# A change to a kernel

A Trainium2 kernel in raw Bass. Each change is traced through the code before it is run; then its result is given, and at the end why.

## The inputs

From the reference program:

~~~python
D_MODEL = 1024
BATCH = 1
SEQ = 1024
DEPTH = 1
N_META = 16
SSM_WIDTH = D_MODEL // 2
SSM_GROUP = 16
SSM_GROUPS = SSM_WIDTH // SSM_GROUP
SSM_STATE = 64
MLSTM_WIDTH = D_MODEL // 2
MLSTM_HEADS = 4
MLSTM_HEAD_DIM = MLSTM_WIDTH // MLSTM_HEADS
MLSTM_CHUNK = 64
QK_CONV = 4
FFN_DIM = 2816
FFN_CONV = 3
NORM_EPS = 1e-6
PAD_LOG_INPUT_GATE = -1e4
IN_WIDTHS = (SSM_WIDTH, MLSTM_WIDTH, MLSTM_WIDTH, MLSTM_WIDTH, MLSTM_WIDTH, MLSTM_HEADS, MLSTM_HEADS, D_MODEL, D_MODEL)
IN_SPLITS = tuple(int(s) for s in np.cumsum(IN_WIDTHS)[:-1])
N_IN = int(sum(IN_WIDTHS))
HEAD_DIM = 64
D_MIX = D_MODEL
RWKV_WIDTH = D_MIX // 2
ATTN_WIDTH = D_MIX - RWKV_WIDTH
RWKV_HEADS = RWKV_WIDTH // HEAD_DIM
ATTN_HEADS = ATTN_WIDTH // HEAD_DIM
W_LORA = max(32, int(round(1.8 * RWKV_WIDTH ** 0.5 / 32)) * 32)
A_LORA = max(32, int(round(1.8 * RWKV_WIDTH ** 0.5 / 32)) * 32)
G_LORA = max(32, int(round(0.6 * RWKV_WIDTH ** 0.8 / 32)) * 32)
ATTN_COLS = 3 * ATTN_WIDTH
def setup_inputs(seed=0):
    out = dict(first_inputs(seed))
    for name, value in second_inputs(seed + 1).items():
        if name != "x":
            out[name + "_2"] = value
    return out
def setup_inputs(seed=0):
    import zlib
    import numpy as np
    out = dict(_drawn_inputs(seed))
    spreads = {}
    factors = {}
    for name, (base, spread) in spreads.items():
        noise = np.random.default_rng([zlib.crc32(name.encode()), seed]).standard_normal(out[name].shape)
        drawn = base * np.exp(spread * noise) if base else spread * noise
        out[name] = jnp.asarray(drawn.astype(out[name].dtype))
    for name, factor in factors.items():
        out[name] = (out[name] * factor).astype(out[name].dtype)
    return out
~~~

## The kernel

This version passes the check below. Parts that the changes do not touch are left out, as marked.

~~~python
from contextlib import ExitStack
import numpy as np
import concourse.bass as bass
from concourse import mybir
F = mybir.dt.float32
R = mybir.dt.float32r
ALU = mybir.AluOpType
ACT = mybir.ActivationFunctionType
AX_X = mybir.AxisListType.X
MUL, ADD, SUB, MAX, MIN = ALU.mult, ALU.add, ALU.subtract, ALU.max, ALU.min
T1 = 1040
CH1 = [(0, 264), (264, 264), (528, 512)]
T2 = 1024
# ... lines 14 to 21 left out
TWO_PI_HI = 6.28125
TWO_PI_LO = 0.0019353071795864769
# ... lines 24 to 29 stand in the diff
    for name, n in (("g_mix_pre", 8), ("g_mix_post", 8), ("wqk", 32), ("bqk", 8), ("bgate", 1), ("g_head", 4),
                    ("ssm_d", 4), ("g_ffn_pre", 8), ("g_ffn_post", 8), ("fconv", 66), ("fcb", 22),
                    ("mix_norm", 8), ("smix", 14), ("w0", 4), ("a0", 4), ("k_k", 4), ("k_a", 4), ("r_k", 4),
# ... lines 33 to 38 left out
END = "end of all"
class Signal:
    def __init__(self, sem):
        self.sem, self.n, self.at, self.total = sem, 0, {}, 0
# ... lines 43 to 48 left out
class Issued:
    def __init__(self, ins):
        self.ins = ins
    def then_inc(self, sig, event=None, by=1):
        sig.n += by
        if event is not None and not sig.total:
            sig.at[event] = sig.n
        if self.ins is not None:
            self.ins.then_inc(sig.sem, by)
        return sig.n
class Lane:
    def __init__(self, eng):
        self.eng, self.seen, self.tile, self.bg, self.rate = eng, {}, 0, [], 1
        self.hold, self.u_done, self.fine, self.due = True, 0, 0, 0.0
    def wait_ge(self, sig, event):
        v = sig.value(event)
        if v > self.seen.get(sig, 0):
            self.seen[sig] = v
            if self.eng is not None:
                self.eng.wait_ge(sig.sem, v)
    def after(self, sig):
        self.wait_ge(sig, sig.n)
# ... lines 71 to 82 left out
    def drain(self):
        while self.bg:
            self.step()
    def mm(self, out, a, b, start, stop, skip=False):
        e = self.eng
        if e is None:
            return Issued(None)
        if skip:
            return Issued(e.matmul(out, a, b, start=start, stop=stop, skip_group_check=True))
        return Issued(e.matmul(out, a, b, start=start, stop=stop))
    def tp(self, out, src, ident):
        return Issued(self.eng and self.eng.transpose(out, src, ident))
    def act(self, out, src, func, bias=None, scale=None, acc=None):
        kw = {}
        if bias is not None:
            kw["bias"] = bias
        if scale is not None:
            kw["scale"] = scale
        if acc is not None:
            kw["accum_out"] = acc
        return Issued(self.eng and self.eng.activation(out, src, func, **kw))
# ... lines 104 to 114 left out
    def cp(self, out, src):
        return Issued(self.eng and self.eng.activation(out, src, ACT.Copy))
    def tt(self, out, a, b, op):
        return Issued(self.eng and self.eng.tensor_tensor(out, a, b, op))
# ... lines 119 to 130 left out
    def vcopy(self, out, src):
        return Issued(self.eng and self.eng.tensor_copy(out, src))
# ... lines 133 to 140 left out
    def dma(self, out, src):
        return Issued(self.eng and self.eng.dma_start(out, src))
# ... lines 143 to 146 left out
class Banks:
    def __init__(self, tensors):
        self.t, self.n, self.order, self.read, self.of = tensors, 0, {}, {}, {}
    def take(self, P, group):
        n, old = self.n, self.order.get(self.n - len(self.t))
        self.n += 1
        self.order[n], self.of[group] = group, self.t[n % len(self.t)]
        if old in self.read:
            P.wait_ge(*self.read[old])
        return self.of[group]
    def __getitem__(self, group):
        return self.of.get(group, self.t[0])
    def done(self, group, sig, event):
        self.read[group] = (sig, event)
class Kernel:
    pass
class Split:
    def __init__(self, hi, lo, border):
        self.h, self.l, self.border = hi, lo, border
    def cut(self, t, k, c0, cn):
        n = c0 >= self.border
        return t[n][:, k, c0 - n * self.border:c0 - n * self.border + cn]
    def hi(self, k, c0, cn):
        return self.cut(self.h, k, c0, cn)
    def lo(self, k, c0, cn):
        return self.cut(self.l, k, c0, cn)
# ... lines 173 to 179 left out
def load_weight(D, K, i):
    if i < len(K.plan):
        _, src, kt = K.plan[i]
# ... lines 183 to 185 left out
        D.dma(K.raws[i % 2][:, 0:kt * 128], src).then_inc(K.raw[i % 2], ("in", i), by=16)
def split_act(A, K, i):
    if i < len(K.plan):
        kt = K.plan[i][2]
# ... lines 190 to 192 left out
        A.cp(K.his[i % 3][:, 0:kt * 128], K.raws[i % 2][:, 0:kt * 128]).then_inc(K.w.act, ("hi", i))
# ... lines 194 to 199 left out
def next_tile(L, K, ahead):
    i = L.tile
    L.tile += 1
# ... lines 203 to 209 stand in the diff
    wh, wl = shape(K.his[i % 3]), shape(K.los[i % 3])
# ... lines 211 to 217 stand in the diff
            x, y = X.hi(k, c0, cn), X.lo(k, c0, cn)
            P.mm(b[:, 0:cn], wh[:, k, :], x, k == 0, False)
            P.mm(b[:, 0:cn], wh[:, k, :], y, False, False)
            op = P.mm(b[:, 0:cn], wl[:, k, :], x, False, k == kt - 1)
            if k < kt - 1 and turns_at(cn, k):
                P.slots(1)
        op.then_inc(S.pe, (name, m, c))
        K.used[i] = (S.pe, (name, m, c))
        P.slots(1)
        if not P.fine:
            P.tick()
# ... lines 229 to 232 left out
class Temps:
    def __init__(self, tiles):
        self.t, self.n, self.read = tiles, {}, {}
    def take(self, L, user, writer):
        n = self.n.get(L, 0)
        self.n[L] = n + 1
        old = self.read.get((n - len(self.t)))
        if writer and old:
            for sig, event in old:
                L.wait_ge(sig, event)
        return n, self.t[n % len(self.t)]
    def done(self, n, *events):
        self.read[n] = events
def normalise_dve(V, K, S, H, rs, c, c0, cn, gname, tmp):
    for k in range(8):
        n, b = tmp.take(V, k, True)
        V.stt(b[:, 0:cn], H[:, k, c0:c0 + cn], K.vec(gname, k), rs[:, c0:c0 + cn], MUL, MUL).then_inc(S.dve, ("y", c, k))
# ... lines 250 to 265 left out
def normalised(P, S):
    def ready(k, c):
# ... lines 268 to 276 left out
def splits_act(A, S, srcs, X, chunks, ready, phased=False):
# ... lines 278 to 284 left out
def splits_rest(L, S, mine, own, srcs, X, chunks, ready, phased=False):
# ... lines 286 to 304 left out
def pause(n):
    for _ in range(n):
        yield
def prenorm_pe(P, K):
    S = K.pn
# ... lines 310 to 318 left out
    S = K.pn
# ... lines 320 to 334 left out
    S = K.pn
    V.step(8 * K0)
    K.tmp1.n[V] = 24
# ... lines 338 to 344 left out
    K.tmp1.n[G] = 24
# ... lines 346 to 357 left out
    s.V = K.VX[:, 0:8 * NB].rearrange("p (r c) -> p r c", r=2)
    s.X = K.VX[:, :].rearrange("p (r q c) -> p r q c", r=2, q=4)
# ... lines 360 to 429 left out
    S, s = K.ssm, ssm_views(K)
# ... lines 431 to 478 left out
    S, s = K.ssm, ssm_views(K)
# ... lines 480 to 509 left out
    S, s = K.ssm, ssm_views(K)
# ... lines 511 to 643 left out
        X = s.X
# ... lines 645 to 660 left out
    S, s = K.ssm, ssm_views(K)
# ... lines 662 to 685 left out
def in1_pe(P, K):
    ready = normalised(P, K.pn)
# ... lines 688 to 692 left out
    S = K.in1
# ... lines 694 to 700 left out
        elif name in "qk":
# ... lines 702 to 729 left out
    S = K.in1
# ... lines 731 to 761 left out
def ya_ready(L, K):
    def ready(k):
# ... lines 764 to 766 left out
    for sig in (K.in1.pe, K.in1.act, K.in1.dve, K.ssm.pe, K.ssm.act, K.ssm.dve, K.ssm.pool, K.pn.pool, *K.s1):
        L.wait_ge(sig, END)
def glu_pe(P, K):
    def ready(k, c):
# ... lines 771 to 775 left out
    S = K.glu
# ... lines 777 to 789 left out
    S = K.glu
# ... lines 791 to 812 left out
    S, g = K.mg, gate_views(K)
# ... lines 814 to 825 left out
    S, g = K.mg, gate_views(K)
# ... lines 827 to 830 left out
    A.act(g.a, g.a, ACT.Exp, scale=-1.0).then_inc(S.act)
    A.after(S.act)
    A.act(g.a, g.a, ACT.Ln, bias=K.one[32:36, :]).then_inc(S.act, "ln")
# ... lines 834 to 836 left out
    A.act(g.B, g.B, ACT.Exp, scale=-1.0).then_inc(S.act, "exp")
# ... lines 838 to 847 left out
    S, g = K.mg, gate_views(K)
# ... lines 849 to 877 left out
    for sig in (K.glu.pe, K.glu.act, K.glu.dve, K.glu.pool):
        L.wait_ge(sig, END)
def in2_act(A, K):
    S = K.in2
# ... lines 882 to 905 left out
    S = K.ml
# ... lines 907 to 939 left out
    S = K.ml
    g = gate_views(K)
    for h in range(4):
        q, k, V = K.m_q[h % 2], K.m_k[h % 2], K.m_V
# ... lines 944 to 986 left out
    S = K.ml
# ... lines 988 to 1034 left out
    S = K.ml
# ... lines 1036 to 1101 left out
    S = K.ml
# ... lines 1103 to 1111 left out
    for sig in (K.in2.pe, K.in2.act, K.ml.pe, K.ml.act, K.ml.dve, K.ml.pool, *K.s2):
# ... lines 1113 to 1115 left out
def merge_pe(P, K):
    S = K.me
    def ready(part):
# ... lines 1119 to 1126 left out
    S = K.me
# ... lines 1128 to 1146 left out
    S = K.me
# ... lines 1148 to 1161 left out
    S = K.me
# ... lines 1163 to 1187 left out
    S = K.me
# ... lines 1189 to 1202 left out
    S = K.me
    for sig in (*K.s1, *K.s2):
# ... lines 1205 to 1214 left out
    for sig in (K.me.pe, K.me.act, K.me.dve, K.me.pool):
# ... lines 1216 to 1219 left out
        self.S, self.cols, self.H, self.X, self.acc, self.rs, self.sq, self.t = S, cols, H, X, acc, rs, sq, t
# ... lines 1221 to 1227 left out
    S, cn = N.S, N.cols[c][1]
    if m > 2:
        A.wait_ge(S.dve, ("acc", c, m - 2))
    for sig, event in source:
# ... lines 1232 to 1235 left out
    S, cn = N.S, N.cols[c][1]
# ... lines 1237 to 1242 left out
    for n, (o, on) in enumerate(N.pieces(c)):
# ... lines 1244 to 1247 left out
    for n, (o, on) in enumerate(N.pieces(c)):
# ... lines 1249 to 1260 left out
    S, cn = N.S, N.cols[c][1]
# ... lines 1262 to 1280 left out
    S, cn = N.S, N.cols[c][1]
# ... lines 1282 to 1304 left out
    S, cn = N.S, N.cols[c][1]
# ... lines 1306 to 1320 left out
    S, cn = N.S, N.cols[c][1]
# ... lines 1322 to 1326 left out
    S = N.S
# ... lines 1328 to 1334 left out
        G.dma(out(m, c), N.h(m, c)).then_inc(stored[m], event, by=16)
def half_pieces(c):
    return ([0, 1], CHN[0:2]) if c == 0 else ([2], CHN[2:3])
def out1_pe(P, K):
    S = K.n2
    def ready(k, c):
        P.wait_ge(K.me.act, ("X", k, 528 if c == 2 else 14))
        P.wait_ge(K.me.dve, ("X", k, 528 if c == 2 else 14))
    for c in HALVES:
        ids, cols = half_pieces(c)
# ... lines 1345 to 1348 left out
        P.fine = 1
def out1_act(A, K):
    S = K.n2
    me_over(A, K)
    for c in HALVES:
        ids, cols = half_pieces(c)
# ... lines 1355 to 1362 left out
        A.bg.append(joined_act(A, K, K.N2, c, lambda L, c=c: L.wait_ge(S.pe, ("wout", c))))
        A.fine = 1
def out1_dve(V, K):
    S = K.n2
    me_over(V, K)
    for c in HALVES:
        ids, cols = half_pieces(c)
# ... lines 1370 to 1374 left out
        V.fine = 1
# ... lines 1376 to 1411 left out
def ffn_pe(P, K, f, ready):
    S = f.S
    for kind, i, g, cs in ffn_items():
        f0, nf = FQ[g]
        if kind == "gu":
            ids, cols = [], []
            for c in cs:
                ids, cols = ids + f.gate[c][0], cols + f.gate[c][1]
# ... lines 1420 to 1422 left out
        for n, c in enumerate(cs):
            if n == 0:
# ... lines 1425 to 1429 left out
                wh, wl = shape(K.his[t % 3]), shape(K.los[t % 3])
# ... lines 1431 to 1446 left out
    S = f.S
# ... lines 1448 to 1499 left out
def ffn_dve(V, K, f, before):
    S = f.S
    d = S.dve
    before(V)
    for kind, i, g, cs in ffn_items():
# ... lines 1505 to 1534 left out
        for c in cs:
            V.slots(nf)
            if g or not f.copies:
# ... lines 1538 to 1544 left out
                V.tt(h, h, K.fg[f.name + "d", g, i, c][:, 0:cn], ADD).then_inc(d, ("d", g, i, c))
# ... lines 1546 to 1557 left out
    for sig in (K.n2.pe, K.n2.act, K.n2.dve, K.n2.pool):
        L.wait_ge(sig, END)
def f1_over(L, K):
    for sig in (K.f1.pe, K.f1.act, K.f1.dve):
# ... lines 1562 to 1565 left out
def join1_sp(D, K, c):
    for sig in K.hs:
# ... lines 1568 to 1573 left out
    for m in range(8):
        D.dma(K.n3x[c][m], K.h1[:, m, 16 + 512 * c:528 + 512 * c]).then_inc(K.hin[c][m], ("n3", c), by=16)
RKV = [(j, n) for j in range(4) for n in range(3)]
IN3 = [(c, name, i) for c in HALVES for name, count in (("wa2", 1), ("gd2", 1), ("rkv", 12), ("aqkv", 12)) for i in range(count)]
# ... lines 1578 to 1597 stand in the diff
WIDE3 = [(16, 512), (528, 512)]
def n3_over(L, K):
    for sig in (K.n3.act, K.n3.dve, K.n3.pool, K.n3.pe):
        L.wait_ge(sig, END)
def in3_act(A, K):
    S = K.in3
    f1_over(A, K)
    for G in K.pG:
# ... lines 1606 to 1683 stand in the diff
        V.stt(dst, dst, vec, G[0:rows, 1:513], MUL, ADD).then_inc(d, ("mix", n))
def in3_sp(D, K):
    S = K.in3
    f1_over(D, K)
    D.dma(K.prot[:, :, :], K.I["a_rot"]).then_inc(K.rotl, by=16)
    for t in IN3:
        c, name, i = t
        next_tile(D, K, load_weight)
        if t == EARLY:
# ... lines 1693 to 1709 stand in the diff
            D.wait_ge(S.dve, ("turned", c, i))
        elif name == "aqkv":
            D.wait_ge(S.act, ("aqkv", c, i))
        else:
# ... lines 1714 to 1722 stand in the diff
    return slice(64 * c, 64 * c + 64)
# ... lines 1724 to 1727 left out
        S = D.S
# ... lines 1729 to 1738 left out
        self.X, self.Xt, self.Y, self.Ln = self.At, self.r, self.lw, self.a
        self.FT, self.O, self.Rh, self.S0 = self.At, self.a, self.lw, S["S0"][:, :]
        self.yc, self.sq, self.rs = self.kk, self.bn, self.cum
def half_over(L, S, u, own):
    if u:
        for sig in (S.pe, S.act, S.dve, S.pool):
            if sig is not own:
                L.wait_ge(sig, ("end", u - 1))
# ... lines 1747 to 1759 stand in the diff
        yield from pause(Q1)
        b = D.ps.take(P, ("n2", u))
        P.wait_ge(S.dve, ("kk2", u))
        P.mm(b[:, 0:512], K.ones64, x.bn, True, True).then_inc(S.pe, ("n2", u))
# ... lines 1764 to 1769 left out
        P.mm(b[:, 0:512], K.ones64, x.bon, True, True).then_inc(S.pe, ("bon", u))
        yield
        def turned(name, src):
# ... lines 1773 to 1814 left out
        for lv in range(5):
# ... lines 1816 to 1821 left out
            by = D.ps.take(P, ("Xt", u, lv))
# ... lines 1823 to 1861 left out
        P.wait_ge(S.dve, ("S", u, 8 - hf))
        P.wait_ge(S.dve, ("R", u))
# ... lines 1864 to 1870 left out
        P.mm(b[:, 0:512], K.ones64, x.yc, True, True).then_inc(S.pe, ("mu", u))
        yield from pause(1 + Q4)
        b = D.ps.take(P, ("var", u))
        P.wait_ge(S.dve, ("sq", u))
        P.mm(b[:, 0:512], K.ones64, x.sq, True, True).then_inc(S.pe, ("var", u))
# ... lines 1876 to 1888 stand in the diff
            A.wait_ge(S.pe, (name, u))
            A.act(out, D.ps[name, u][:, 0:512], ACT.Sigmoid, bias=K.vec(vec, j)).then_inc(a, (name, u))
# ... lines 1891 to 1909 left out
        A.act(x.lw, x.cum, ACT.Exp, scale=-1.0).then_inc(a, ("e3", u))
# ... lines 1911 to 1913 left out
        A.act(D.pc[:, :], by64(x.cum)[:, :, 63], ACT.Exp).then_inc(a, ("e5", u))
        yield
        def turned(name, out):
            A.wait_ge(S.pe, (name, u))
            A.cp(out, by64(D.ps[name, u][:, 0:512])).then_inc(a, (name, u))
# ... lines 1919 to 1934 left out
        def keep(name, out, shape=by64):
            A.wait_ge(S.pe, (name, u))
            A.cp(out, shape(D.ps[name, u][:, 0:512])).then_inc(a, (name, u))
# ... lines 1938 to 1963 left out
def rwkv_dve(V, K, g):
    D, S = K.rw[g], K.rws[g]
    x = Half(D)
# ... lines 1967 to 1972 stand in the diff
        yield
# ... lines 1974 to 1976 left out
        V.ts(x.kk, x.k, K.vec("k_k", j), None, MUL).then_inc(d)
# ... lines 1978 to 1989 left out
        V.ts(x.a, x.a, -1.0, K.vec("k_a", j), ADD, MUL).then_inc(d)
# ... lines 1991 to 1993 left out
        V.stt(x.bon, x.r, K.vec("r_k", j), x.k2, MUL, MUL).then_inc(d, ("bon0", u))
# ... lines 1995 to 1999 left out
        V.wait_ge(K.rl.pool, END)
        V.wait_ge(d, ("bon0", u))
        V.scan(x.cum, K.reset[:, :], x.lw, 0.0, MUL, ADD).then_inc(d, ("cum", u))
# ... lines 2003 to 2059 left out
        V.tt(by64(x.FT), id3, D.pc[:, :].unsqueeze(2).broadcast_to([128, 8, 64]), MUL).then_inc(d)
# ... lines 2061 to 2066 left out
        V.wait_ge(S.pe, ("R", u))
        V.tt(by64(x.Rh), by64(ps["R", u][:, 0:512]), x.AR[:, :, 1, :], ADD).then_inc(d, ("R", u))
        ps.done(("R", u), d, ("R", u))
# ... lines 2070 to 2083 stand in the diff
        V.stt(x.yc, ps["mu", u][:, 0:512], -1.0 / 64, x.yc, MUL, ADD).then_inc(d, ("mu", u))
        ps.done(("mu", u), d, ("mu", u))
# ... lines 2086 to 2093 left out
        V.ts(x.yc, x.yc, K.vec("ln_w", j), K.vec("ln_b", j), MUL, ADD).then_inc(d)
        V.after(d)
        V.tt(x.yc, x.yc, x.bon, ADD).then_inc(d)
# ... lines 2097 to 2102 stand in the diff
def rwkv_pool(G, K, g):
    D, S = K.rw[g], K.rws[g]
# ... lines 2105 to 2110 stand in the diff
        yield
        yield
        G.wait_ge(S.act, ("e4", u))
        G.after(S.pool)
        G.tt(x.k2, x.k2, x.kk, MUL).then_inc(S.pool, ("tk2b", u))
        S.pool.at["end", u] = S.pool.n
        yield from pause(52)
# ... lines 2118 to 2131 stand in the diff
    D.dma(K.aq[:, :], K.attn[j]).then_inc(K.a_ld, by=16)
    D.dma(K.ak[:, :], K.attn[4 + j]).then_inc(K.a_ld, by=16)
    if j:
        D.wait_ge(S.pe, ("t", j - 1, 15))
# ... lines 2136 to 2152 stand in the diff
        P.wait_ge(K.a_ld, ("in", j))
        for c in (0, 4):
            b = ps.take(P, ("v", j, c))
# ... lines 2156 to 2159 left out
        def scores(u):
            i = u // 2
            chunks = [(c0, min(512, 128 * (i + 1) - c0)) for c0 in range(0, 128 * (i + 1), 512)]
# ... lines 2163 to 2200 left out
        for c in (0, 4):
            b = ps.take(P, ("y", j, c))
            for n in range(4):
                op = P.tp(b[:, 128 * n:128 * n + 128], K.HB[:, 4 + j, 128 * (c + n):128 * (c + n) + 128], K.ident)
            op.then_inc(S.pe, ("y", j, c))
        yield
# ... lines 2207 to 2213 stand in the diff
        for c in (0, 4):
            A.wait_ge(S.pe, ("v", j, c))
            A.cp(K.aVT[:, 128 * c:128 * c + 512], ps["v", j, c][:, :]).then_inc(a, ("VT", j))
# ... lines 2217 to 2219 left out
        def weights(u):
            i, h = UNITS[u]
            n = 128 * (i + 1)
            T = K.aA[(18 * j + 1 + u) % 2]
            col = slice(2 * i + h, 2 * i + h + 1)
            A.wait_ge(S.dve, ("m", j, u))
            A.act(T[:, 0:n], T[:, 0:n], ACT.Exp, bias=K.amx[:, col], scale=-1.0, acc=K.aden[:, col]).then_inc(a, ("e", j, u))
        def turned(u):
# ... lines 2228 to 2233 left out
            for c0 in range(0, i + 1, 4):
                cn = min(4, i + 1 - c0)
                A.wait_ge(S.pe, ("t", j, u, c0))
                A.cp(PT[:, 128 * c0:128 * (c0 + cn)], ps["t", j, u, c0][:, 0:128 * cn]).then_inc(a, ("p", j, u))
                ps.done(("t", j, u, c0), a, ("p", j, u))
        def values(u):
            i, h = UNITS[u]
            A.wait_ge(S.pe, ("w", j, u))
            A.cp(HO[:, i, h, :], ps["w", j, u][:, 0:64]).then_inc(a, ("o", j, u))
# ... lines 2243 to 2256 left out
        A.root(a, K.amx[:, :], K.amx[:, :], K.eps6, 1.0 / 64, ("sd", j))
        yield from pause(2 + Q5)
        yield
# ... lines 2260 to 2265 stand in the diff
        V.wait_ge(K.a_mask, END)
        for u in range(18):
            if u < 16:
                i, h = UNITS[u]
                n = 128 * (i + 1)
                T = K.aA[(18 * j + 1 + u) % 2]
# ... lines 2272 to 2292 left out
        V.recip(K.aden[:, :], K.aden[:, :]).then_inc(d)
        V.after(d)
        V.tt(O, O, bc(K.aden[:, :]), MUL).then_inc(d)
# ... lines 2296 to 2299 left out
        V.reduce(K.amx[:, :], OQ, ADD).then_inc(d, ("ss", j))
        V.wait_ge(S.act, ("sd", j))
        V.tt(O, O, bc(K.amx[:, :]), MUL).then_inc(d, ("norm", j))
        yield from pause(2 + Q5)
        V.wait_ge(S.pe, ("y", j, 4))
        for c in (0, 4):
            V.ts(K.HB[:, 4 + j, 128 * c:128 * c + 512], ps["y", j, c][:, :], K.vec("attn_g", j), None, MUL).then_inc(
# ... lines 2307 to 2309 left out
def in3_over(L, K):
    for sig in (K.in3.pe, K.in3.act, K.in3.dve, *K.pst):
        L.wait_ge(sig, END)
    for sig in K.hs:
        L.wait_ge(sig, ("h2", 1))
def braid(streams):
    late, step = streams[1], 0
    while streams:
        step += 1
        for s in list(streams):
            if s is late and step < LAG:
# ... lines 2321 to 2348 stand in the diff
            L.wait_ge(sig, END)
def plain_pe(P, K, N, c):
# ... lines 2351 to 2353 left out
def plain_act(A, K, N, c, free):
# ... lines 2355 to 2358 left out
    for k in range(8):
        A.wait_ge(N.S.dve, ("y", c, k))
        A.cp(N.X.hi(k, *N.cols[c]), N.t[k % 2][:, 0:512]).then_inc(N.S.act, ("hi", c, k))
# ... lines 2362 to 2367 left out
def out2_pe(P, K):
    S = K.n4
    heads_over(P, K)
    def ready(k, c):
# ... lines 2372 to 2378 left out
        P.fine = 1
def out2_act(A, K):
    S = K.n4
# ... lines 2382 to 2388 left out
        A.bg.append(plain_act(A, K, K.N5, c, lambda L, c=c: L.wait_ge(S.pe, ("wout2", c))))
        A.fine = 1
def out2_dve(V, K):
    S = K.n4
# ... lines 2393 to 2407 left out
        V.fine = 1
def out2_pool(G, K):
    S = K.n4
# ... lines 2411 to 2437 left out
def last_sp(D, K):
    for c, (c0, cn) in enumerate(CH2):
        for m in range(8):
            D.wait_ge(K.n6.dve, ("out", c, m))
            D.dma(K.out[:, m, c0:c0 + cn], K.HB[:, m, c0:c0 + cn]).then_inc(K.outs, by=16)
    D.wait_ge(K.outs, END)
    for m in range(8):
        D.wait_ge(K.hs[m], END)
def make_signals(K):
    for name in ("pn", "in1", "ssm", "glu", "mg", "in2", "ml", "me", "n2", "f1", "n3", "in3", "rl", "at", "n4", "n5", "f2", "n6"):
        K.stages[name] = Stage(K, name)
    t = K.stages
    K.pn, K.in1, K.ssm, K.glu, K.mg, K.in2, K.ml = [t[n] for n in ("pn", "in1", "ssm", "glu", "mg", "in2", "ml")]
    K.me, K.n2, K.f1, K.n3, K.in3, K.rl = [t[n] for n in ("me", "n2", "f1", "n3", "in3", "rl")]
    K.at, K.n4, K.n5, K.f2, K.n6 = [t[n] for n in ("at", "n4", "n5", "f2", "n6")]
    K.rws = [Stage(K, f"rw{g}") for g in range(2)]
    K.w, K.gt, K.c = Kernel(), Kernel(), Kernel()
    K.w.act, K.w.dve = K.named("w_act"), K.named("w_dve")
    K.gt.pe, K.gt.dve = K.named("gt_pe"), K.named("gt_dve")
    K.c.cst, K.c.vec, K.c.pool, K.c.dve = [K.named("c_" + n) for n in ("cst", "vec", "pool", "dve")]
    several = lambda name, n: [K.named(f"{name}{i}") for i in range(n)]
    K.raw, K.x, K.hs = several("w_raw", 2), several("x_in", 8), several("h_out", 8)
    K.hin = [several("h_inA", 8), several("h_inB", 8)]
    K.s1, K.s2, K.m_ld, K.mgl = several("s1_out", 2), several("s2_out", 2), several("qk_in", 2), several("mg_in", 3)
    K.pst = several("p_out", 4)
    K.gpad, K.ssm_ld, K.m_v, K.rotl = [K.named(n) for n in ("gpad", "ssm_in", "vo_in", "rot_in")]
    K.lora, K.a_mask, K.a_ld, K.outs = [K.named(n) for n in ("lora_in", "mask_in", "a_in", "outs")]
def make_memory(K, nc, cx):
    I = K.I
    dram = lambda name, n, T: [nc.dram_tensor(f"{name}{i}", [128, T], F).ap() for i in range(n)]
    K.mq, K.mo, K.rkv, K.attn = dram("mq", 12, T1), dram("mo", 20, T1), dram("rkv", 12, T2), dram("attn", 12, T2)
    K.h1, K.h2 = [nc.dram_tensor(f"h{i}", [128, 8, T], F).ap() for i, T in ((1, T1), (2, T2))]
    ps = [cx.enter_context(nc.psum_tensor(f"ps{i}", [128, 512], F)) for i in range(8)]
    K.fg, K.sb, K.atb = Banks(ps[0:4]), Banks(ps[4:8]), Banks(ps[4:8])
# ... lines 2472 to 2478 stand in the diff
    K.HB, vecs, cst, small = sb("HB", [128, 8, T1]), sb("vecs", [128, NV]), sb("cst", [128, 1224]), sb("small", [128, 8])
    K.vec = lambda name, i: vecs[:, VCOLS[name][0] + i:VCOLS[name][0] + i + 1]
    K.vecs, K.cst, K.small = vecs, cst, small
    K.ident, K.ones, K.ones64 = cst[:, 0:128], cst[:, 128:256], cst[:, 256:384]
    K.triu_neg, K.perm, K.mtri = cst[:, 384:512], cst[:, 512:640], cst[:, 640:768]
    K.levels = cst[:, 768:1216].rearrange("p (a x) -> p a x", x=64)
    K.mask64, K.mask16 = cst[:, 1216:1218], cst[:, 1218:1220]
    K.eps6, K.eps64, K.one, K.zero2 = small[:, 0:1], small[:, 1:2], small[:, 2:3], small[:, 4:6]
    K.raws = [sb(f"w_raw{i}", [128, 1024]) for i in range(2)]
    K.his = [sb(f"w_hi{i}", [128, 1024], R) for i in range(3)]
    K.los = [sb(f"w_lo{i}", [128, 1024], R) for i in range(3)]
# ... lines 2490 to 2496 stand in the diff
        K.UC, K.EC = ob("UC", [128, 9, 4]), ob("EC", [128, 9, 4])
        with ExitStack() as c1:
# ... lines 2499 to 2520 left out
        sb = scope(c4)
        K.YA, K.YB = [Whole(*[sb(f"y{n}_{h}", [128, 4, T1], R) for h in "hl"]) for n in "ab"]
        K.mgt = tiles(sb, "mg", 3, 512)
    def mixer(cx, tag):
        sb, f = scope(cx), Kernel()
        f.G, f.C = tiles(sb, "G" + tag, 4, 514), tiles(sb, "C" + tag, 4, 512)
# ... lines 2527 to 2531 left out
        sb = scope(cx)
        f.hf, f.lf = [[sb(f"over{tag}{h}{c}", [128, 3072]) for c in "AB"] for h in "hl"]
# ... lines 2534 to 2549 left out
    place = lambda c, at, n: f.hf[1][:, at:at + n] if c == 0 else f.lf[1][:, at:at + n]
# ... lines 2551 to 2555 left out
    with ExitStack() as c8:
        sb = scope(c8)
        rows = lambda g, names, w: K.rw[g].S.update({n: sb(f"r{g}_{n}", [128, w]) for n in names})
        spare = lambda n: sb(f"spare{n}", [128, n])
# ... lines 2560 to 2585 stand in the diff
    f.name, f.S, f.X, f.cols, f.kind, f.vconv, f.vcb, f.copies = "ffn2", K.f2, K.X2, CH2, ACT.Silu, "fconv2", "fcb2", False
# ... lines 2587 to 2642 left out
def pool_program(G, K):
# ... lines 2644 to 2654 left out
    G.drain()
# ... lines 2656 to 2663 left out
def act_program(A, K):
    A.dma(K.cst[:, :], K.I["cst"]).then_inc(K.c.cst, by=16)
    A.dma(K.vecs[:, :], K.I["vecs"]).then_inc(K.c.vec, by=16)
# ... lines 2667 to 2671 left out
    A.wait_ge(K.c.vec, END)
# ... lines 2673 to 2675 left out
    A.drain()
# ... lines 2677 to 2683 left out
    A.drain()
    merge_act(A, K)
    out1_act(A, K)
    ffn_act(A, K, K.F1, lambda L: None)
    in3_act(A, K)
    A.drain()
    A.fine = 0
    heads_act(A, K)
    out2_act(A, K)
    ffn_act(A, K, K.F2, lambda L: None)
    A.drain()
def dve_program(V, K):
    V.bg.append(ssm_dve(V, K))
# ... lines 2697 to 2699 left out
    V.wait_ge(K.c.cst, END)
    V.wait_ge(K.c.vec, END)
# ... lines 2702 to 2704 left out
    V.drain()
# ... lines 2706 to 2710 left out
    V.vcopy(K.sel4[:, :, :], K.cst[0:4, 1220:1224].unsqueeze(2).broadcast_to([4, 4, 128])).then_inc(K.c.dve, "sel4")
# ... lines 2712 to 2715 left out
    V.drain()
    merge_dve(V, K)
    out1_dve(V, K)
    ffn_dve(V, K, K.F1, lambda L: None)
    in3_dve(V, K)
    V.drain()
    V.fine = 0
    heads_dve(V, K)
    out2_dve(V, K)
    ffn_dve(V, K, K.F2, lambda L: L.wait_ge(K.n4.dve, END))
    V.drain()
def pe_program(P, K):
    P.bg.append(ssm_pe(P, K))
    P.step()
    P.wait_ge(K.c.cst, END)
# ... lines 2731 to 2733 left out
    P.drain()
# ... lines 2735 to 2742 left out
    P.drain()
    P.rate = 1
    merge_pe(P, K)
    out1_pe(P, K)
    ffn_pe(P, K, K.F1, normalised(P, K.n2))
    in3_pe(P, K)
    P.drain()
    P.fine = 0
    heads_pe(P, K)
    out2_pe(P, K)
    ffn_pe(P, K, K.F2, normalised(P, K.n5))
    P.drain()
def build(nc, I, out):
    with ExitStack() as cx:
        K = Kernel()
        K.I, K.out, K.all, K.stages, K.used, K.plan = I, out, [], {}, {}, list(weight_plan(I))
        def signal(name):
            K.all.append(Signal(cx.enter_context(nc.semaphore("s_" + name))))
# ... lines 2761 to 2829 left out
def constants():
# ... lines 2831 to 2836 left out
    perm = np.zeros((128, 128), np.float32)
# ... lines 2838 to 2858 left out
    rot = np.zeros((128, 2, 1024), np.float32)
# ... lines 2860 to 2938 left out
def kernel(**inputs):
# ... lines 2940 to 2943 left out
    I = {n[3:]: nc.dram_tensor(n, a.shape, mybir.dt.from_np(a.dtype), kind="ExternalInput").ap()
# ... lines 2945 to 2950 left out
~~~

## The check

Each version is built for the chip and then run in the instruction-level simulator with its race detector on. The run must end, and the outputs must be finite and agree with the reference within bounds. A version can fail by a data race, a semaphore race, a deadlock, NaN or inf, wrong values, a read of memory that it has not written, or a refusal by the build. The simulator fills memory that was never written with NaN and refuses most reads of bytes that still belong to an earlier tile.

## Change 1, to the kernel above

~~~diff
--- before.py
+++ after.py
@@ -24,6 +24,7 @@
 SC = float(128 ** -0.5)
 LN_EXP = 6
 LAG, K0, RS, RM, NG, PRE, MID, POST, HN, Q1, Q2, Q3, Q4, Q5 = 20, 1, 3, 5, 4, 42, 18, 8, 8, 1, 1, 1, 1, 1
+BESIDE, BEG, ATT = 0.55, 6, 2
 VCOLS = {}
 def _vec_layout():
     at = 0
@@ -203,7 +204,7 @@
     if i and ahead is not None:
         ahead(L, K, i + (4 if ahead is load_weight else 2))
     return i
-def dense(P, K, S, name, m, kt, X, ready, chunks, ids=None):
+def dense(P, K, S, name, m, kt, X, ready, chunks, ids=None, ring=None):
     i = next_tile(P, K, None)
     assert K.plan[i][0] == name, (i, K.plan[i], name)
     shape = lambda t: t[:, 0:kt * 128].rearrange("p (k n) -> p k n", k=kt)
@@ -211,7 +212,7 @@
     P.wait_ge(K.w.act, ("hi", i))
     P.wait_ge(K.w.dve, ("lo", i))
     for c, (c0, cn) in zip(ids or range(len(chunks)), chunks):
-        b = K.fg.take(P, (name, m, c))
+        b = (ring or K.fg).take(P, (name, m, c))
         op = None
         for k in range(kt):
             ready(k, c)
@@ -1578,20 +1579,35 @@
 SPILL3 = {t: n for n, t in enumerate(t for t in IN3 if t[1] in ("rkv", "aqkv"))}
 SHIFT3 = {t: n for n, t in enumerate(t for t in IN3 if t[1] != "aqkv")}
 PLACE3 = {(t[1], t[2]): n for n, t in enumerate(t for t in IN3 if t[1] != "aqkv" and t[0] == 0)}
-EARLY, LATER = (1, "rkv", 6), (1, "aqkv", 8)
+EARLY, BEGIN = (0, "aqkv", 4), (1, "wa2", 0)
+def pairs3(K, c):
+    return K.pG2 if c else K.pG
+def spills3(K, c):
+    return K.pS2 if c else K.pS
+def banks3(K, c):
+    return K.fh if c else K.fg
+def turned3(K, c):
+    return K.sr if c else K.sb
+def lora_place(K, c, rows):
+    if c:
+        return K.HB[rows, 0 if rows.stop <= 64 else 2, 512:1024]
+    return K.HB[rows, 4 if rows.stop <= 64 else 5, 0:512]
 def turns(name, i):
-    return name == "aqkv" and i % 3 < 2
+    return name == "aqkv" and i >= 0 and i % 3 < 2
 def in3_pe(P, K):
     S = K.in3
     ready = normalised(P, K.n3)
     behind = None
     def rotate(c, i):
         n = SPILL3[c, "aqkv", i]
-        b = K.sb.take(P, ("rot", c, i))
+        b = turned3(K, c).take(P, ("rot", c, i))
         P.wait_ge(S.act, ("aqkv", c, i))
-        P.mm(b[:, 0:512], K.perm, K.pS[n % 4][:, :], True, True).then_inc(S.pe, ("rot", c, i))
+        P.mm(b[:, 0:512], K.perm, spills3(K, c)[n % 4], True, True).then_inc(S.pe, ("rot", c, i))
     for c, name, i in IN3:
-        dense(P, K, S, name, i, 8, K.X, ready, [WIDE3[c]], [c])
+        if (c, name, i) == BEGIN:
+            P.wait_ge(S.dve, ("rot", 0, 10))
+            heads_begin(P, K, rwkv_pe)
+        dense(P, K, S, name, i, 8, K.X, ready, [WIDE3[c]], [c], banks3(K, c))
         if behind:
             rotate(*behind)
         behind = (c, i) if turns(name, i) else None
@@ -1606,78 +1622,85 @@
         A.cp(G[:, 0:1], K.zero2[:, 0:1]).then_inc(S.act)
     for t in IN3:
         c, name, i = t
+        if t == BEGIN:
+            heads_begin(A, K, rwkv_act)
         next_tile(A, K, split_act)
         A.slots(8)
-        if t == EARLY:
-            n3_over(A, K)
-            A.cp(K.WA2[:, :], K.HB[0:64, 4, 0:T2]).then_inc(K.rl.act)
-            A.cp(K.GD2[:, :], K.HB[0:96, 5, 0:T2]).then_inc(K.rl.act)
+        ring = banks3(K, c)
         if name == "aqkv":
             n = SPILL3[t]
             A.wait_ge(K.pst[n % 4], ("out", n - 4))
             A.wait_ge(S.pe, (name, i, c))
-            s, b = K.pS[n % 4][:, :], K.fg[name, i, c][:, 0:512]
+            s, b = spills3(K, c)[n % 4], ring[name, i, c][:, 0:512]
             if i % 3 == 0:
                 A.act(s, b, ACT.Copy, scale=0.125).then_inc(S.act, ("aqkv", c, i))
             else:
                 A.cp(s, b).then_inc(S.act, ("aqkv", c, i))
-            K.fg.done((name, i, c), S.act, ("aqkv", c, i))
+            ring.done((name, i, c), S.act, ("aqkv", c, i))
             continue
         n, place = SHIFT3[t], PLACE3[name, i]
-        G = K.pG[n % 2]
+        G = pairs3(K, c)[n % 2]
         if n >= 2:
             A.wait_ge(S.dve, ("mix", n - 2))
         A.wait_ge(S.pe, (name, i, c))
-        A.cp(G[:, 1:513], K.fg[name, i, c][:, 0:512]).then_inc(S.act)
+        A.cp(G[:, 1:513], ring[name, i, c][:, 0:512]).then_inc(S.act)
         if c == 0:
-            A.cp(K.halo3[:, place:place + 1], K.fg[name, i, c][:, 511:512]).then_inc(S.act, (name, c, i))
+            A.cp(K.halo3[:, place:place + 1], ring[name, i, c][:, 511:512]).then_inc(S.act, (name, c, i))
         else:
             A.wait_ge(S.act, (name, 0, i))
             A.cp(G[:, 0:1], K.halo3[:, place:place + 1]).then_inc(S.act, (name, c, i))
-        K.fg.done((name, i, c), S.act, (name, c, i))
+        ring.done((name, i, c), S.act, (name, c, i))
         if name == "wa2":
             A.wait_ge(S.dve, ("mix", n))
-            A.act(K.HB[0:32, 4, 512 * c:512 * c + 512], K.HB[0:32, 4, 512 * c:512 * c + 512], ACT.Tanh).then_inc(S.act, "wa")
+            w = lora_place(K, c, slice(0, 32))
+            A.act(w, w, ACT.Tanh).then_inc(S.act, ("wa", c))
         if name == "gd2":
             A.wait_ge(S.dve, ("mix", n))
-            A.act(K.HB[0:96, 5, 512 * c:512 * c + 512], K.HB[0:96, 5, 512 * c:512 * c + 512], ACT.Sigmoid).then_inc(
-                S.act, "gd")
+            w = lora_place(K, c, slice(0, 96))
+            A.act(w, w, ACT.Sigmoid).then_inc(S.act, ("gd", c))
 def in3_dve(V, K):
     S = K.in3
     d = S.dve
     f1_over(V, K)
+    def rotate(c, i):
+        n = SPILL3[c, "aqkv", i]
+        s, rt, rot = spills3(K, c)[n % 4], K.prt[:, :], K.prot[:, :, 512 * c:512 * c + 512]
+        V.wait_ge(K.rotl, END)
+        V.wait_ge(S.pe, ("rot", c, i))
+        V.after(d)
+        V.tt(rt, turned3(K, c)["rot", c, i][:, 0:512], rot[:, 1, :], MUL).then_inc(d, ("rot", c, i))
+        turned3(K, c).done(("rot", c, i), d, ("rot", c, i))
+        V.tt(s, s, rot[:, 0, :], MUL).then_inc(d)
+        V.after(d)
+        V.tt(s, s, rt, ADD).then_inc(d, ("turned", c, i))
     for t in IN3:
         c, name, i = t
+        if t == BEGIN:
+            V.tt(K.ident2[:, :], K.ident[:, 0:64], K.ident[:, 64:128], ADD).then_inc(K.c.dve, "ident2")
+            heads_begin(V, K, rwkv_dve)
         next_tile(V, K, split_dve)
         V.slots(8)
-        if t == EARLY:
+        if c == 1 and i == 0 and name == "rkv":
             n3_over(V, K)
-            V.tt(K.ident2[:, :], K.ident[:, 0:64], K.ident[:, 64:128], ADD).then_inc(K.c.dve, "ident2")
+            for row in (6, 7):
+                V.wait_ge(K.hs[row], ("h2", 1))
         if name == "aqkv":
-            if turns(name, i):
-                n = SPILL3[t]
-                s, rt, rot = K.pS[n % 4][:, :], K.prt[:, :], K.prot[:, :, 512 * c:512 * c + 512]
-                V.wait_ge(K.rotl, END)
-                V.wait_ge(S.pe, ("rot", c, i))
-                V.after(d)
-                V.tt(rt, K.sb["rot", c, i][:, 0:512], rot[:, 1, :], MUL).then_inc(d, ("rot", c, i))
-                K.sb.done(("rot", c, i), d, ("rot", c, i))
-                V.tt(s, s, rot[:, 0, :], MUL).then_inc(d)
-                V.after(d)
-                V.tt(s, s, rt, ADD).then_inc(d, ("turned", c, i))
+            if turns("aqkv", i - 1):
+                rotate(c, i - 1)
             continue
         n = SHIFT3[t]
-        G = K.pG[n % 2]
+        G = pairs3(K, c)[n % 2]
         if name == "rkv":
             m = SPILL3[t]
             if m >= 4:
                 V.wait_ge(K.pst[m % 4], ("out", m - 4))
-            dst, rows, vec = K.pS[m % 4][:, :], 128, K.vec("smix", 4 * (i % 3) + i // 3)
+            dst, rows, vec = spills3(K, c)[m % 4], 128, K.vec("smix", 4 * (i % 3) + i // 3)
         else:
-            row, rows, at = (4, 64, 12) if name == "wa2" else (5, 96, 13)
-            V.wait_ge(K.hs[row], ("h2", c))
+            rows, at = (64, 12) if name == "wa2" else (96, 13)
+            for row in (0, 2, 4, 5):
+                V.wait_ge(K.hs[row], ("h2", c))
             V.wait_ge(K.n3.dve, ("y", c, 7))
-            dst, vec = K.HB[0:rows, row, 512 * c:512 * c + 512], K.vec("smix", at)[0:rows, :]
+            dst, vec = lora_place(K, c, slice(0, rows)), K.vec("smix", at)[0:rows, :]
         V.wait_ge(S.act, (name, c, i))
         V.tt(dst, G[0:rows, 0:512], G[0:rows, 1:513], SUB).then_inc(d)
         V.after(d)
@@ -1693,17 +1716,6 @@
             n3_over(D, K)
             D.dma(K.wl[:, :], K.I["lora_wa"]).then_inc(K.lora, by=16)
             D.dma(K.gl[:, :], K.I["lora_g"]).then_inc(K.lora, by=16)
-            D.dma(K.amask[:, :], K.I["a_mask"]).then_inc(K.a_mask, by=16)
-            for g in range(2):
-                for n in range(3):
-                    at = SPILL3[0, "rkv", 6 * g + n]
-                    D.wait_ge(K.pst[at % 4], ("out", at))
-                rwkv_load(D, K, g, 0)
-        if t == LATER:
-            for n in range(3):
-                at = SPILL3[1, "aqkv", n]
-                D.wait_ge(K.pst[at % 4], ("out", at))
-            attention_load(D, K, 0)
         if name == "rkv":
             D.wait_ge(S.dve, ("mix", SHIFT3[t]))
         elif turns(name, i):
@@ -1714,9 +1726,18 @@
             continue
         n = SPILL3[t]
         dst = (K.rkv if name == "rkv" else K.attn)[4 * (i % 3) + i // 3]
-        D.dma(dst[:, 512 * c:512 * c + 512], K.pS[n % 4][:, :]).then_inc(K.pst[n % 4], ("out", n), by=16)
+        D.dma(dst[:, 512 * c:512 * c + 512], spills3(K, c)[n % 4]).then_inc(K.pst[n % 4], ("out", n), by=16)
 def halves(g):
-    return [(2 * g, 0), (2 * g, 1), (2 * g + 1, 0), (2 * g + 1, 1)]
+    return [(2 * g, 0), (2 * g + 1, 0), (2 * g + 1, 1), (2 * g, 1)]
+def first_half_over(L, K):
+    n3_over(L, K)
+    for sig in K.hs:
+        L.wait_ge(sig, ("h2", 1))
+    L.wait_ge(K.in3.pe, ("aqkv", 11, 0))
+    L.wait_ge(K.in3.act, ("aqkv", 0, 11))
+    L.wait_ge(K.in3.dve, ("turned", 0, 10))
+    for n in range(20, 24):
+        L.wait_ge(K.pst[n % 4], ("out", n))
 def heads(h):
     return slice(64 * h, 64 * h + 64)
 def block(c):
@@ -1747,13 +1768,14 @@
 def rwkv_pe(P, K, g):
     D, S = K.rw[g], K.rws[g]
     x = Half(D)
+    yield from pause(BEG)
+    P.wait_ge(K.in3.act, ("aqkv", 0, 11))
     for u, (j, hf) in enumerate(halves(g)):
-        g0 = 512 * hf
         P.wait_ge(K.lora, END)
-        P.wait_ge(K.rl.act, END)
+        P.wait_ge(K.in3.act, ("wa", hf))
         for name, rows in (("lw", slice(0, 32)), ("a", slice(32, 64))):
             b = D.ps.take(P, (name, u))
-            P.mm(b[:, 0:512], K.wl[rows, 128 * j:128 * j + 128], K.WA2[rows, g0:g0 + 512], True, True).then_inc(
+            P.mm(b[:, 0:512], K.wl[rows, 128 * j:128 * j + 128], lora_place(K, hf, rows), True, True).then_inc(
                 S.pe, (name, u))
         yield
         yield
@@ -1876,13 +1898,16 @@
         yield
         yield from pause(1 + Q4)
         b = D.ps.take(P, ("g", u))
-        P.mm(b[:, 0:512], K.gl[0:96, 128 * j:128 * j + 128], K.GD2[0:96, g0:g0 + 512], True, True).then_inc(
+        P.wait_ge(K.in3.act, ("gd", hf))
+        P.mm(b[:, 0:512], K.gl[0:96, 128 * j:128 * j + 128], lora_place(K, hf, slice(0, 96)), True, True).then_inc(
             S.pe, ("g", u))
         S.pe.at["end", u] = S.pe.n
 def rwkv_act(A, K, g):
     D, S = K.rw[g], K.rws[g]
     x = Half(D)
     a = S.act
+    yield from pause(BEG)
+    first_half_over(A, K)
     for u, (j, hf) in enumerate(halves(g)):
         half_over(A, S, u, a)
         for name, out, vec in (("lw", x.lw, "w0"), ("a", x.a, "a0")):
@@ -1967,6 +1992,10 @@
     d, ps = S.dve, D.ps
     id3 = K.ident2[:, :].unsqueeze(1).broadcast_to([128, 8, 64])
     level = lambda n: K.levels[:, n, :].unsqueeze(1).broadcast_to([128, 8, 64])
+    a16 = lambda s: s.rearrange("p (a x) -> p a x", x=16)
+    yield from pause(BEG)
+    first_half_over(V, K)
+    V.wait_ge(K.c.dve, "ident2")
     for u, (j, hf) in enumerate(halves(g)):
         half_over(V, S, u, d)
         V.wait_ge(S.act, ("a", u))
@@ -2070,14 +2099,19 @@
         yield
         if hf == 0:
             V.mset(x.S0[:, 0:64], 0.0).then_inc(d, ("S", u, 0))
+        elif u == 2:
+            V.vcopy(x.S0[:, 0:64], x.S0[:, 512:576]).then_inc(d, ("S", u, 0))
         else:
-            V.vcopy(x.S0[:, 0:64], x.S0[:, 512:576]).then_inc(d, ("S", u, 0))
+            V.vcopy(a16(x.S0[:, 0:64]), D.kept).then_inc(d, ("S", u, 0))
         V.wait_ge(S.act, ("O", u))
         for c in range(8 - hf):
             V.wait_ge(S.pe, ("S", u, c))
             V.tt(x.S0[:, block(c + 1)], ps["S", u, c][:, 0:64], x.O[:, block(c)], ADD).then_inc(d, ("S", u, c + 1))
             ps.done(("S", u, c), d, ("S", u, c + 1))
             yield
+        if u == 0:
+            V.after(d)
+            V.vcopy(D.kept, a16(x.S0[:, 512:576])).then_inc(d)
         yield
         yield from pause(Q4)
         V.wait_ge(S.pe, ("mu", u))
@@ -2097,6 +2131,8 @@
         yield from pause(1 + Q4)
         V.after(d)
         V.wait_ge(S.pe, ("g", u))
+        if u == 3:
+            V.wait_ge(K.rws[1 - g].pe, ("g", 3) if g else ("a", 3))
         V.tt(K.HB[:, j, 512 * hf:512 * hf + 512], x.yc, ps["g", u][:, 0:512], MUL).then_inc(d, ("y", u))
         ps.done(("g", u), d, ("y", u))
         d.at["end", u] = d.n
@@ -2105,6 +2141,8 @@
     x = Half(D)
     for u, (j, hf) in enumerate(halves(g)):
         half_over(G, S, u, S.pool)
+        if u:
+            rwkv_load(G, K, g, u)
         yield from pause(7 + Q1 + Q2)
         G.wait_ge(S.act, ("e3", u))
         G.tt(x.ka, x.k2, x.lw, MUL).then_inc(S.pool, ("tka", u))
@@ -2118,14 +2156,10 @@
 def rwkv_load(D, K, g, u):
     T, (j, hf) = K.rw[g], halves(g)[u]
     for n in range(3):
+        at = SPILL3[hf, "rkv", 3 * j + n]
+        D.wait_ge(K.pst[at % 4], ("out", at))
+    for n in range(3):
         D.dma(T.in3[:, n, :], K.rkv[4 * n + j][:, 512 * hf:512 * hf + 512]).then_inc(T.ld, ("in", u), by=16)
-def rwkv_sp(D, K, g):
-    T, S = K.rw[g], K.rws[g]
-    for u in range(4):
-        half_over(D, S, u, None)
-        if u:
-            rwkv_load(D, K, g, u)
-        yield from pause(58)
 UNITS = [(i, h) for i in range(8) for h in range(2)]
 def attention_load(D, K, j):
     S = K.at
@@ -2136,17 +2170,17 @@
     D.dma(K.aA[(18 * j) % 2][:, :], K.attn[8 + j]).then_inc(K.a_ld, ("in", j), by=16)
 def attention_sp(D, K):
     S = K.at
+    in3_over(D, K)
+    D.dma(K.amask[:, :], K.I["a_mask"]).then_inc(K.a_mask, by=16)
     for j in range(4):
         if j:
+            D.wait_ge(K.a_ld, ("in", j - 1))
             D.wait_ge(S.pe, ("w", j - 1, 15))
-            attention_load(D, K, j)
-        yield
-        yield
-        yield from pause(34)
-        yield from pause(2 + Q5)
-        yield
+        attention_load(D, K, j)
 def attention_pe(P, K):
     S, ps = K.at, K.atb
+    yield from pause(ATT)
+    in3_over(P, K)
     for j in range(4):
         yield
         V = K.aA[(18 * j) % 2]
@@ -2207,7 +2241,11 @@
 def attention_act(A, K):
     S, ps = K.at, K.atb
     a = S.act
+    yield from pause(ATT)
+    in3_over(A, K)
     for j in range(4):
+        for g in range(2 if j < 2 else 0):
+            A.wait_ge(K.rws[g].pe, ("g", 1) if j else ("a", 1))
         yield
         if j:
             A.wait_ge(S.pe, ("w", j - 1, 15))
@@ -2260,6 +2298,8 @@
 def attention_dve(V, K):
     S, ps = K.at, K.atb
     d = S.dve
+    yield from pause(ATT)
+    in3_over(V, K)
     for j in range(4):
         yield
         yield
@@ -2321,28 +2361,35 @@
                 continue
             if next(s, END) == END:
                 streams.remove(s)
+        yield
+def heads_begin(L, K, rwkv):
+    L.drain()
+    L.streams = [rwkv(L, K, 0), rwkv(L, K, 1)]
+    L.bg.append(braid(L.streams))
+    L.fine = BESIDE
+def heads_rest(L, attention):
+    L.streams.append(attention)
+    L.drain()
+    L.fine = 0
 def heads_pe(P, K):
-    in3_over(P, K)
-    braid([rwkv_pe(P, K, 0), rwkv_pe(P, K, 1), attention_pe(P, K)])
+    heads_rest(P, attention_pe(P, K))
 def heads_act(A, K):
-    in3_over(A, K)
-    braid([rwkv_act(A, K, 0), rwkv_act(A, K, 1), attention_act(A, K)])
+    heads_rest(A, attention_act(A, K))
 def heads_dve(V, K):
-    in3_over(V, K)
-    V.wait_ge(K.c.dve, "ident2")
-    braid([rwkv_dve(V, K, 0), rwkv_dve(V, K, 1), attention_dve(V, K)])
+    heads_rest(V, attention_dve(V, K))
 def heads_pool(G, K):
     S = K.rl.pool
     n3_over(G, K)
     G.mset(K.reset[:, :], 1.0).then_inc(S)
     G.after(S)
     G.mset(by64(K.reset[:, :])[:, :, 0:1], 0.0).then_inc(S)
-    in3_over(G, K)
-    streams = [rwkv_pool(G, K, 0), rwkv_pool(G, K, 1)]
-    braid(streams)
+    for g in range(2):
+        rwkv_load(G, K, g, 0)
+    first_half_over(G, K)
+    G.bg.append(braid([rwkv_pool(G, K, 0), rwkv_pool(G, K, 1)]))
+    G.drain()
 def heads_sp(D, K):
-    in3_over(D, K)
-    braid([rwkv_sp(D, K, 0), rwkv_sp(D, K, 1), attention_sp(D, K)])
+    attention_sp(D, K)
 def heads_over(L, K):
     for S in (*K.rws, K.at):
         for sig in (S.pe, S.act, S.dve, S.pool):
@@ -2472,7 +2519,8 @@
     K.rw = [Kernel(), Kernel()]
     for g in range(2):
         K.rw[g].ps, K.rw[g].ld = Banks(ps[2 * g:2 * g + 2]), K.named(f"rw{g}_in")
-    K.rings = [K.fg, K.sb, K.atb, K.rw[0].ps, K.rw[1].ps]
+    K.fh, K.sr = Banks(ps[4:6]), Banks(ps[6:8])
+    K.rings = [K.fg, K.sb, K.atb, K.fh, K.sr, K.rw[0].ps, K.rw[1].ps]
     def scope(cx):
         return lambda name, shape, t=F: cx.enter_context(nc.sbuf_tensor(name, shape, t))
     sb = scope(cx)
@@ -2490,7 +2538,9 @@
     tiles = lambda sb, name, n, width: [sb(f"{name}{i}", [128, width]) for i in range(n)]
     xs = ExitStack()
     sb = scope(xs)
-    K.X = Split([sb("XHA", [128, 8, 528], R), sb("XHB", [128, 8, 512], R)], [sb("XLA", [128, 8, 528], R), sb("XLB", [128, 8, 512], R)], 528)
+    XHA, XLA = [sb(n, [128, 8, 528], R) for n in ("XHA", "XLA")]
+    XHB, XLB = [sb(n, [128, 8, 512], R) for n in ("XHB", "XLB")]
+    K.X = Split([XHA, XHB], [XLA, XLB], 528)
     K.pn.X = K.X
     with ExitStack() as outer:
         ob = scope(outer)
@@ -2560,26 +2610,27 @@
         narrow, wide = ("t0", "t1", "t2", "t3", "t4", "bon", "Xa"), ("AR", "BK", "GB", "GK", "AM")
         for D in K.rw:
             D.S = {}
-        rows(0, narrow, 512)
         rows(0, wide, 1024)
-        rows(0, ("S0",), 576)
-        K.rw[0].pc = sb("r0_pc", [128, 8])
+        rows(0, narrow[0:4], 512)
+        for g, D in enumerate(K.rw):
+            rows(g, ("S0",), 576)
+            D.pc, D.kept = sb(f"r{g}_pc", [128, 8]), K.HB[:, 4 * g:4 * g + 4, 1024:1040]
+        K.amx, K.aden = sb("a_mx", [128, 16]), sb("a_den", [128, 16])
+        spare(80)
+        K.aq, A0, K.aVT, A1 = sb("a_q", [128, 1024]), sb("a_A0", [128, 1024]), sb("a_VT", [128, 1024]), sb("a_A1", [128, 1024])
+        K.aA, K.aPT = [A0, A1], tiles(sb, "a_PT", 2, 1024)
+        K.ak, K.amask = sb("a_k", [128, 1024]), sb("a_mask", [128, 1024])
         rows(1, wide, 1024)
-        rows(1, narrow[0:4], 512)
-        spare(184)
-        K.ident2 = sb("ident2", [128, 64])
-        K.WA2, K.GD2, K.wl, K.gl = sb("r_WA", [64, 1024]), sb("r_GD", [96, 1024]), sb("r_wl", [64, 512]), sb("r_gl", [96, 512])
-        K.reset, K.amask, K.ak = sb("r_reset", [128, 512]), sb("a_mask", [128, 1024]), sb("a_k", [128, 1024])
-        K.amx, K.aden = sb("a_mx", [128, 16]), sb("a_den", [128, 16])
-        spare(432)
+        rows(1, narrow[0:2], 512)
         for g, D in enumerate(K.rw):
             D.in3 = sb(f"r{g}_in", [128, 3, 512])
+        K.pG2 = tiles(sb, "p_G", 2, 513)
+        rows(0, narrow[4:7], 512)
+        rows(1, narrow[2:4], 512)
+        K.wl, K.gl, K.reset = sb("r_wl", [64, 512]), sb("r_gl", [96, 512]), sb("r_reset", [128, 512])
         rows(1, narrow[4:7], 512)
-        rows(1, ("S0",), 576)
-        K.rw[1].pc = sb("r1_pc", [128, 8])
-        spare(952)
-        K.aq, A0, K.aVT, A1 = sb("a_q", [128, 1024]), sb("a_A0", [128, 1024]), sb("a_VT", [128, 1024]), sb("a_A1", [128, 1024])
-        K.aA, K.aPT = [A0, A1], tiles(sb, "a_PT", 2, 1024)
+        K.pS2 = [K.HB[:, 6 + n // 2, 512 * (n % 2):512 * (n % 2) + 512] for n in range(4)]
+        K.ident2 = cst[:, 428:492]
     sb = scope(cx)
     K.X2 = Split([sb("X2HA", [128, 8, 512], R), sb("X2HB", [128, 8, 512], R)], [sb("X2LA", [128, 8, 512], R), sb("X2LB", [128, 8, 512], R)], 512)
     f = K.F2 = mixer(cx, "2")
~~~

### Trace

1. The diff, hunk by hunk.
- Constants `BESIDE, BEG, ATT`.
- `dense` gains `ring`.
- in3: `EARLY` moves to (0,"aqkv",4) and `BEGIN` is (1,"wa2",0). Second-half copies `pG2`, `pS2`, `fh`, `sr` and `lora_place` in HB replace WA2/GD2. The DVE rotate runs one tile later.
- SP: amask, rwkv and attention preloads leave in3.
- `halves` order changes, and `first_half_over` is new.
- rwkv PE/ACT/DVE get `pause(BEG)` and waits. The DVE saves state in `D.kept` and waits before the u=3 output.
- Pool issues `rwkv_load`.
- Attention waits `in3_over` itself.
- `braid` becomes a generator in `L.bg`.
- Memory: PSUM rings `fh` = ps4-5 and `sr` = ps6-7, reordered X tiles, a repacked c8, and `ident2 = cst[:, 428:492]`.

2. PSUM banks. In c=0, `fg` is ps0-3 and `sb` is ps4-7. In c=1, `fh`/`sr` take ps4-7 and the two rwkv rings take ps0-3. Do old readers still hold a bank? For ps4-7, PE waits `S.dve, ("rot", 0, 10)`, the last c=0 rotation, before the first `fh` matmul. Any norm reader of n3 is done because `ready(k, c)` precedes each matmul. For ps0-3, rwkv_pe waits `K.in3.act, ("aqkv", 0, 11)`, the last `fg` reader. Attention's `atb` reuses ps4-7 after `in3_over(P, K)`. The Trainium skill says two engines on one bank × quadrant collide; these waits separate them.

3. Rotation shift. For i=0, `turns("aqkv", -1)` is false through `i >= 0`. For i=1 and 2, tiles 0 and 1 are rotated; for i=11, tile 10. All eight per half are covered. PE issues rotate(i) after dense(i+1), and the DVE reads it in tile i+1. Can SP, waiting `("turned", c, i)`, starve tile i+1? SP has already called `load_weight` for i+4 when it waits, so weights are available. Closed.

4. `EARLY` at tile 18 makes SP wait `n3_over`. Weights through tile 22 are already requested, so ACT blocks on tile 23's raw at its tile 21. The c=1 normalisation must therefore be issued by then. `A.slots(8)` per tile gives 21·8 slots, but the stepping rate and the n3 length are left out. This is a possible deadlock that the printed lines do not establish.

5. c8 space, in floats per partition. Region one: wide 5120 + narrow 2048 + two S0 1152 + two pc 16 + mx/den 32 + spare 80 = 8448 = 2·8·528, exactly XHA+XLA. Region two: aq, A0, aVT, A1 4096 + PT 2048 + ak, amask 2048 = 8192, exactly XHB+XLB. So rwkv 0 sits on the first half of X and attention on the second. `first_half_over` waits `K.in3.pe, ("aqkv", 11, 0)`, and attention waits `in3_over`. By the sum of sizes the rest ends at 32514; the old layout ended at 35088. Space is no problem.

6. The rest of c8, by the sum of sizes: wide1 from 16640, in3 at 22784, pG2 at 25856, narrow 0 at 26882, wl/gl at 29442, reset at 30466. Do these meet the live `prt`, `prot`, `halo3` or c=0 `pS`? Their placement is left out. wl/gl, reset and u=0 loads follow `n3_over`; rwkv scratch follows `first_half_over`, including `("out", 20..23)`. pG2 is written at tile 26 before `first_half_over` in ACT order: PE's wait on rot(0,10) proves c=0 mixes finished, but not the store of pS. This stays unknown rather than a finding.

7. Lora inputs. For c=1, wa is HB row 0 and gd is row 2, columns 512:1024. Writers: DVE after `("h2", c)` on rows 0, 2, 4, 5, then ACT with ("wa", c)/("gd", c), which PE waits for. Partitions 32:64 match `K.wl[rows, ...]`. Output u=3 for g=0 overwrites row 0, and g=1 row 2. The added waits are `("a", 3)` of group 1 and `("g", 3)` of group 0; each group's own reader precedes its output. Group 1 lags 19 steps, and its ("a",3) needs no output of group 0 u=3, so no cycle. The c=0 copies in rows 4 and 5 are overwritten by attention j=0 and 1, whose ACT waits ("a",1) and ("g",1) of both groups. Closed.

8. `pS2` is HB rows 6-7. DVE waits `n3_over` and hs 6, 7 before the first rkv tile of c=1. ACT's first spill is n=36 and waits out 32, itself after the DVE writes. Attention j=2, 3 comes after `in3_over`, which contains pst END.

9. State order for g=0: (0,0), (1,0), (1,1), (0,1). At u=0 the last write is block(8) = S0[:,512:576], then `V.after(d)` and the copy to `kept`. u=1 starts from zero; u=2 takes S0[:,512:576] from u=1 (same head); u=3 takes `kept`. Shapes: 64 as 4×16 against HB[:,4g:4g+4,1024:1040]. Neither the lora, output nor pS2 columns pass 1024, so `kept` survives. Many waits on `d` separate its write and read. Values agree.

10. Pool loads: `half_over(G, S, u, S.pool)` skips Pool's own end, which the old SP did wait for. Is `G.tt(x.k2, ...)` known complete when in3 is overwritten? The consumer chain of `tk2b` goes through PE and DVE, whose ("end", u-1) are waited, so its completion should be implied, although the consumers' waits are left out. All three sources `("out", at)` are waited; u=2 needs c=1 rkv spills. At 0.55·8 ≈ 4.4 steps a tile, u=2 is reached only around the end of in3, so no tight cycle.

11. Interleaving. ACT and DVE issue 8 slots before waiting for PE's tile; PE at tile T needs ACT only up to T-2 for its two `fh` banks. All three use `BESIDE`, so one engine does not run far ahead. `L.streams.append(attention)` extends the list that braid iterates, and braid is still alive, since about 230 steps exceed 26·4.4 ≈ 114.

12. `ident2` overlies part of `triu_neg` (384:512). The DVE writes it at BEGIN, after `f1_over`; the mLSTM users precede the FFN. `rwkv_dve` waits "ident2". A later use of triu_neg is not printed. `spills3` drops `[:, :]` on `K.pS`; whether those are already slices is left out.

13. Attention loads now start after `in3_over(D, K)`. The added `D.wait_ge(K.a_ld, ("in", j - 1))` keeps each round's increments on `a_ld` behind the last. Amask is written after X's last reader.

14. No fault follows from the printed lines. The riskiest new access is the u=3 output over the second-half lora inputs in HB; `V.wait_ge(K.rws[1 - g].pe, ...)` closes it. Remaining risk is a race in the unseen placement of step 6 and the early SP wait of step 4. The forecast is a pass.

Verdict before the run: it passes the check (chance of passing: 66 in 100).

### Result

The version failed with a data race.

~~~text
RaceCondition: Single-core race (core 0)
WRITE(X2LA) without proper synchronization with prior op WRITE(a_q) that updates s_a_in to 160, but this WRITE only waited on s_a_in >= 0. The prior op is SDMA packets on HWDGE queue of SP (qSPDynamicHW) engines 0,1,2,3,4,5,6,7,8,9,10,11,12,13,14,15 (#355 on engine 0).
Prior Instruction I-997 :  SP DMACopy wait:S[s_a_in]>=144 out=[dt.float32@a_q_set:[[1024, 128], [1, 1024]]] in=[dt.float32@attn3_set:[[1024, 128], [1, 1024]]] queue=qSPDynamicHW mode=Copy oob_is_err=True cce_op=AluOpType.bypass single_packet=False ant_dge_precooked=True  update:S[s_a_in]+=16
Current Instruction I-9877 : DVE TensorTensor wait:S[s_n4_act]>=1 out=[dt.float32r@X2LA_set:[[4096, 128], [1, 512]]] in=[dt.float32@HB_set:[[8320, 128], [1, 512]], dt.float32@X2HA_set:[[4096, 128], [1, 512]]] op=AluOpType.subtract  update:S[s_n4_dve]++1
~~~

## Why change 1 failed

Another version passed the same check. Against the failing version:

~~~diff
--- before.py
+++ after.py
@@ -2737,8 +2737,6 @@
     out1_act(A, K)
     ffn_act(A, K, K.F1, lambda L: None)
     in3_act(A, K)
-    A.drain()
-    A.fine = 0
     heads_act(A, K)
     out2_act(A, K)
     ffn_act(A, K, K.F2, lambda L: None)
@@ -2769,8 +2767,6 @@
     out1_dve(V, K)
     ffn_dve(V, K, K.F1, lambda L: None)
     in3_dve(V, K)
-    V.drain()
-    V.fine = 0
     heads_dve(V, K)
     out2_dve(V, K)
     ffn_dve(V, K, K.F2, lambda L: L.wait_ge(K.n4.dve, END))
@@ -2797,8 +2793,6 @@
     out1_pe(P, K)
     ffn_pe(P, K, K.F1, normalised(P, K.n2))
     in3_pe(P, K)
-    P.drain()
-    P.fine = 0
     heads_pe(P, K)
     out2_pe(P, K)
     ffn_pe(P, K, K.F2, normalised(P, K.n5))
~~~

In the failing version `heads_begin` puts the two rwkv streams into `L.streams` and appends `braid(L.streams)` to `L.bg`. The unchanged programs still run `A.drain()`, `V.drain()` and `P.drain()` between `in3_*` and `heads_*`. `drain` loops `while self.bg:`, so the braid runs until its streams are exhausted. `heads_rest` then does `L.streams.append(attention)` on a list that no generator in `bg` reads, and its own `L.drain()` finds nothing. ACT, DVE and PE therefore emit no attention at all.

SP still issues `attention_load`. Each round adds 3·16 = 48 to `s_a_in`: 48, 96, 144. The first load of j=3, into `a_q`, waits for 144 and updates to 160, as printed. Apart from SP's own wait for the round before, the printed wait on `a_ld` belongs to an attention consumer (`P.wait_ge(K.a_ld, ("in", j))`), which is never emitted, so DVE writes X2LA over `a_q` having waited for `s_a_in >= 0`.

Before change 1 the drains were harmless, because `heads_*` called `braid` with all three streams directly. The repair deletes all three pairs of lines, so the braid is alive when attention joins: a cure, since the attention work itself returns. A chip would be harmed: by the code attention is never computed, and the Trainium skill's DMA page says only the completion semaphore shows that data has landed.

The trace in hindsight. Step 11 went wrong. It said that `L.streams.append(attention)` "extends the list that braid iterates, and braid is still alive, since about 230 steps exceed 26·4.4 ≈ 114". It compared step counts inside in3 and assumed that nothing runs between `in3_act` and `heads_act`. The printed `act_program` has `A.drain()` there, followed by `A.fine = 0`, and the DVE and PE programs have the same. Reading `while self.bg: self.step()` against `heads_rest` shows an exhausted generator. The trace gave no count for its 230; the deleted `rwkv_sp`, with `pause(58)` in each of four halves, gives 232, but no length keeps a generator alive through a drain.

Step 13 then checked the order of `a_ld` among SP's own loads, but not whether any consumer instruction is ever emitted. The attention parts of steps 2, 7 and 8 rest on waits inside generators that never run. Step 4's possible deadlock did not show up in the passing version, which keeps the same `EARLY`. Step 14 is false as well: the fault does follow from printed lines, and the u=3 output that it called the riskiest access was not the one that raced. The float sums of step 5 hold on recount.

To carry over. When a change moves work into a background generator that a later call extends, read the unchanged caller between the two calls for a drain that exhausts it, and confirm that the added stream is still emitted on every engine.
